# A change to a kernel

A Trainium2 kernel in raw Bass. Each change is traced through the code before it is run; then its result is given, and at the end why.

## The inputs

From the reference program:

~~~python
D_MODEL = 1024
BATCH = 1
SEQ = 256
DEPTH = 2
N_MIXERS = 2
N_ATTN_LAYERS = (DEPTH + 1) // 2
N_SSM_LAYERS = DEPTH // 2
HEAD_DIM = 64
N_HEADS = D_MODEL // (2 * HEAD_DIM)
Q_BLOCK = 128
REL_BUCKETS = 32
REL_MAX_DIST = 128
GROUP_CH = 16
GROUPS = D_MODEL // GROUP_CH
SSM_STATE = 64
SSM_CHUNK = 128
D_FF = 2816
FFN_RESIDUAL = 0.5
PLE_DIM = 256
N_NORMS = 8
RMS_EPS = 1e-6
NEG_INF = -1e30
DEPTH_2 = 1
N_Q_HEADS = 8
N_KV_HEADS = 2
WINDOW = 128
ATT_BLOCK = 128
N_BUCKETS = 32
MAX_DISTANCE = 128
REC_HEADS = 4
REC_KEY_DIM = 128
REC_VAL_DIM = 128
REC_CHUNK = 64
EPS = 1e-6
ATT_Q_W = N_Q_HEADS * HEAD_DIM
ATT_KV_W = N_KV_HEADS * HEAD_DIM
REC_K_W = REC_HEADS * REC_KEY_DIM
REC_V_W = REC_HEADS * REC_VAL_DIM
IN_W = ATT_Q_W + 2 * ATT_KV_W + 2 * REC_K_W + 2 * REC_V_W + 2 * D_MODEL
_drawn_inputs = setup_inputs
def setup_inputs(seed=0):
    out = dict(first_inputs(seed))
    for name, value in second_inputs(seed + 1).items():
        if name != "x":
            out[name + "_2"] = value
    return out
def setup_inputs(seed=0):
    import zlib
    import numpy as np
    out = dict(_drawn_inputs(seed))
    spreads = {}
    factors = {'ssm_lam_re': 64.0,
     'ssm_b_re': 2.856,
     'ssm_b_im': 2.865,
     'ssm_c_re': 2.846,
     'ssm_c_im': 2.875,
     'ssm_b_glu': 8.0,
     'rel_bias_2': 3.139,
     'norm_ffn1_2': 6.564,
     'norm_mix_2': 4.636,
     'attn_sinks_2': 64.0,
     'rec_norm_2': 34.198,
     'norm_ffn2_2': 6.859,
     'norm_ple_2': 64.0,
     'w_ple_gate_2': 2.921}
    for name, (base, spread) in spreads.items():
        noise = np.random.default_rng([zlib.crc32(name.encode()), seed]).standard_normal(out[name].shape)
        drawn = base * np.exp(spread * noise) if base else spread * noise
        out[name] = __import__('jax').numpy.asarray(drawn.astype(out[name].dtype))
    for name, factor in factors.items():
        out[name] = (out[name] * factor).astype(out[name].dtype)
    return out
~~~

## The kernel

This version passes the check below. Parts that the changes do not touch are left out, as marked.

~~~python
import math
from contextlib import ExitStack
import numpy as np
import concourse.bass as bass
from concourse import mybir
D = 1024
S = 256
FF = 2816
NF = FF // 128
U = 2048
HU = U // 2
# ... lines 12 to 18 stand in the diff
NG = 23
MAGIC = 12582912.0
TWO_PI = 6.2831850051879883
FFN_AT = (0, 98, 174, 256, 332, 452)
ATTN_AT, PLE_AT, GLU_AT, MIX_AT = 66, (164, 322, 518), 240, 398
N_HALF = 528
N_SET = 13
POST = (1, 2, 3, 4, 5, 6, 7, 8)
GATED = (4, 6, 8, 12)
PLACED, STORED = 5, 12
# ... lines 29 to 45 stand in the diff
    base = [0]
    for n in per:
# ... lines 48 to 50 left out
n_sq = counts([n + 2 for n in N_SQ1])
n_yg = counts(N_SQ1)
# ... lines 53 to 55 left out
n_gate = counts([2 * int(k in GATED) for k in range(N_SET)])
n_one = counts([1] * N_SET)
n_tr = counts([1 if k == PLACED else 0 if k == STORED else 2 for k in range(N_SET)])
n_ev = counts([0 if k in (PLACED, STORED) else 2 for k in range(N_SET)])
# ... lines 60 to 62 left out
    def wait_ge(self, s, n):
        if self.seen.get(id(s), 0) < n:
            self.seen[id(s)] = n
            self.e.wait_ge(s, n)
class Weave:
# ... lines 68 to 71 left out
    def fill(self, n=1):
        while n and self.tasks:
            t = self.tasks.pop(0)
            if next(t, t) is not t:
                self.tasks.append(t)
                n -= 1
# ... lines 78 to 87 left out
def program(nc, w, rows, cols, pT, b1c, ssm_s, ssm_b, ssm_c, ssm_cc, oh, idn, eo, x, out, scr):
    f32, f32r, i32 = mybir.dt.float32, mybir.dt.float32r, mybir.dt.int32
    ALU, ACT, AX = mybir.AluOpType, mybir.ActivationFunctionType, mybir.AxisListType
    MUL, ADD, SUB, MAX, BYP = ALU.mult, ALU.add, ALU.subtract, ALU.max, ALU.bypass
    ctx = ExitStack()
    with ctx:
        def sb(name, shape, dt=f32):
            return ctx.enter_context(nc.sbuf_tensor(name, shape, dt))
        def sem(name):
            return ctx.enter_context(nc.semaphore(name))
# ... lines 98 to 102 left out
        xhi = sb("xhi", [128, 8, S], f32r)
        xlo = sb("xlo", [128, 8, S], f32r)
        hhi = sb("hhi", [128, 4, S], f32r)
        hlo = sb("hlo", [128, 4, S], f32r)
        wk = sb("wk", [128, 4 * S])
# ... lines 108 to 113 left out
        idt = sb("idt", [128, 128])
# ... lines 115 to 120 left out
        PS = ctx.enter_context(nc.psum_tensor("PS", [128, 8, 512], f32))
# ... lines 122 to 135 left out
        def in128(a):
            return a.rearrange("p (b t) -> p b t", t=128)
# ... lines 138 to 144 left out
        s_raw = [sem(f"s_raw{i}") for i in range(NRAW)]
        s_row = [sem(f"s_row{i}") for i in range(2)]
        l_x = [sem(f"l_x{i}") for i in range(2)]
        l_id, l_b1, l_ct, l_snk, l_lam, l_eo = (sem("l_" + n) for n in ("id", "b1", "ct", "snk", "lam", "eo"))
        l_pr = sem("l_pr")
        l_tab = [sem(f"l_tab{k}") for k in range(2)]
        l_big = [sem(f"l_big{k}") for k in range(2)]
        s_scr = sem("s_scr")
        l_par = sem("l_par")
        l_bc = sem("l_bc")
        l_ca = sem("l_ca")
        l_gb = sem("l_gb")
# ... lines 157 to 162 stand in the diff
        s_phi, s_plo, s_gate, s_gated = (sem(n) for n in ("s_phi", "s_plo", "s_gate", "s_gated"))
        s_g8, s_vv, s_lam, s_lexp, s_qk = (sem(n) for n in ("s_g8", "s_vv", "s_lam", "s_lexp", "s_qk"))
        a_sc, a_add, a_max, a_exp, a_rc, a_at, a_pt, a_aT, a_av, a_sq, a_r, a_on, a_xt, a_oh, a_ol = (
            sem("a_" + n) for n in
            ("sc", "add", "max", "exp", "rc", "at", "pt", "aT", "av", "sq", "r", "on", "xt", "oh", "ol"))
        s_turn, s_aT, s_c0, s_k0, s_k5, s_wT, s_xr, m_gg, m_Sv, m_av2, m_sf = (
            sem(n) for n in ("s_turn", "s_aT", "s_c0", "s_k0", "s_k5", "s_wT", "s_xr", "m_gg", "m_Sv", "m_av2", "m_sf"))
        s_vc, s_gc, s_sin, s_zc, s_zk, s_sp, s_kp, s_kb, s_wt, s_wl, s_cst = (
            sem(n) for n in ("s_vc", "s_gc", "s_sin", "s_zc", "s_zk", "s_sp", "s_kp", "s_kb", "s_wt", "s_wl", "s_cst"))
        s_pt, s_u, s_uv, s_pw, s_z0, s_in, s_st, s_ys, s_gelu, s_ghi, s_glo, s_z1, s_z2, s_sig = (
            sem(n) for n in ("s_pt", "s_u", "s_uv", "s_pw", "s_z0", "s_in", "s_st", "s_ys", "s_gelu", "s_ghi", "s_glo",
                             "s_z1", "s_z2", "s_sig"))
        m_lb, m_lexp, m_aT, m_zero, m_f, m_q, m_aq, m_ak, m_av, m_ii, m_rg, m_sg = (
            sem(n) for n in ("m_lb", "m_lexp", "m_aT", "m_zero", "m_f", "m_q", "m_aq", "m_ak", "m_av", "m_ii", "m_rg", "m_sg"))
# ... lines 177 to 257 left out
        ii = cut(2 * 512).rearrange("p (h n) -> p h n", h=2)
# ... lines 259 to 282 left out
            return a.rearrange("p (g t) -> p g t", t=16)
        def half_(a, u):
# ... lines 285 to 300 stand in the diff
            def weights(v):
                while at[0] <= min((v - 1) // 2 + NRAW, N_HALF // 2 - 1):
                    u = at[0]
                    at[0] += 1
                    if u >= NRAW:
                        q.wait_ge(s_lo, 2 * (u - NRAW) + 2)
                    sp.dma_start(raw[:, u % NRAW, :], w[u]).then_inc(s_raw[u % NRAW], 16)
            def row(i):
                sp.dma_start(gr[:, i % 2, :], rows[i:i + 1, :].to_broadcast([128, D])).then_inc(s_row[i % 2], 16)
            def settle_rows(k):
                weights(LAST[BEFORE[k]] + 4 if k else 3)
                if k in ROW_G1:
                    q.wait_ge(s_yg, n_yg(k, 1))
# ... lines 314 to 317 left out
            def bias_in(k):
                if k:
                    q.wait_ge(s_X, n_x(8, 1))
# ... lines 321 to 327 stand in the diff
                for i, (a, o, n) in enumerate(((0, 0, 256), (256, 128, 128))):
                    src = bass.AP(tensor=scr.tensor, offset=scr.offset + k * 16 * 384 + o, ap=[[1, 128], [384, b_nh[k]], [1, n]])
                    sp.dma_start(big[k][:, :, a:a + n], src).then_inc(l_big[k], 16)
            def ple_in(layer):
                q.wait_ge(s_X, n_x((2, 6, 10)[layer], 1))
                sp.dma_start(pr_t, pT[layer]).then_inc(l_pr, 16)
            sp.dma_start(X[:, 0, :], x[0, 0:128, :]).then_inc(l_x[0], 16)
            row(0)
            sp.dma_start(idt[:, :], idn).then_inc(l_id, 16)
# ... lines 337 to 347 left out
            weights(LAST["v"])
            q.wait_ge(s_xn, n_two(1, 1))
# ... lines 350 to 364 stand in the diff
            weights(LAST["ffn2"] - 1)
            q.wait_ge(s_ys, 1)
# ... lines 367 to 388 left out
        def gpsimd(g):
# ... lines 390 to 400 left out
            def settle(k):
                for h in range(2):
                    if k in POST:
                        q.wait_ge(s_sq, n_sq(k, h, 1))
                        rstd(ms1[k][h], r1[k][h], ss1[k][h], 0, None, 1e-6 / W_OF[k] ** 2, s_r1)
                    q.wait_ge(s_sq, n_sq(k, h))
                    rstd(ms2[k][h], r2[k][h], ss2[k][h], 0, None, 1e-6, s_r2)
# ... lines 408 to 476 left out
        def scalar(a):
            q = Waits(a)
            bg, ahead = Weave(), Ahead()
            def split(v):
                for u in ahead.upto(v):
                    q.wait_ge(s_raw[u // 2 % NRAW], 16 * (u // 2 // NRAW + 1))
                    if u >= NSLOT:
                        q.wait_ge(s_used, u - NSLOT + 1)
                    a.activation(whi[:, u % NSLOT, :], raw[:, u // 2 % NRAW, u % 2 * HU:u % 2 * HU + HU], ACT.Copy).then_inc(s_hi, 1)
            def half_unit(v, n=1):
                split(v + AHEAD)
                bg.fill(n)
            def linear(name, kts, head=1, tail=1, there=None, n_fill=1):
                v0 = LAST[name] - kts + 1
                for ks in groups(kts, head, tail):
                    for k in ks:
                        split(v0 + k + (AHEAD if len(ks) == 1 else 0))
                        if there:
                            there(k)
                    bg.fill(n_fill)
# ... lines 497 to 518 left out
            def evict_hi(k, h):
                if k == STORED:
                    return
                if k == PLACED:
# ... lines 523 to 526 left out
                    for s in range(T):
                        for j in range(2):
                            a.activation(u[32 * s:32 * s + 32, :, j, :], p[32 * j:32 * j + 32, :, :, s], ACT.Copy).then_inc(s_u, 1)
                    return
                for kq in range(2):
                    q.wait_ge(s_tr, n_tr(k, h, kq))
                    p = PS[:, tr_bank(k, h, kq), :].rearrange("p (k t) -> p k t", k=4)
                    a.activation(xhi[:, 4 * kq:4 * kq + 4, 128 * h:128 * h + 128], p, ACT.Copy).then_inc(s_xhi, 1)
            def settle(k, h, mid=-1, end=-1):
                squares(k, h)
                squares2(k, h)
                split(mid)
                evict_hi(k, h)
                split(end)
            def sigmoid(k, h, z):
# ... lines 542 to 567 stand in the diff
                a.activation(phi[:, 0:2, :], pr_t, ACT.Copy).then_inc(s_phi, 1)
            def ple(layer):
                k = (3, 7, 11)[layer]
                v = PLE_AT[layer]
                settle(k, 0, v + 2, v + 3)
                settle(k, 1, v + 5, v + 9)
# ... lines 574 to 580 stand in the diff
                for h in range(i, 8, 2):
                    n = h // 2
# ... lines 583 to 695 left out
            def s5():
                for m in range(2):
# ... lines 698 to 706 left out
                    a.activation(xhi[:, 4 * m:4 * m + 4, :], yg[:, 4 * m:4 * m + 4, :], ACT.Copy).then_inc(s_ghi, 1)
                linear("glu1", 8)
                linear("glu2", 8, tail=6)
                for h in range(2):
# ... lines 711 to 717 stand in the diff
                    half_unit(v0[0])
                    half_unit(v0[0] + 1)
                    v0[0] += 2
                    return v0[0]
# ... lines 722 to 768 left out
                def sliding():
                    for j in range(4):
# ... lines 771 to 793 left out
                        q.wait_ge(a_av, 8 + j + 1)
                        a.activation(hhi[:, j, :], PS[:, 6, 0:S], ACT.Copy).then_inc(a_oh, 1)
# ... lines 796 to 801 stand in the diff
                for j in range(2):
                    q.wait_ge(s_used, pair())
                    a.activation(fq[:, 2 * j:2 * j + 2, :], two(4 + n % 2), ACT.Sigmoid).then_inc(m_sf, 1)
                    n += 1
                for j in range(2):
                    q.wait_ge(s_used, pair())
                    a.activation(qq[:, 2 * j:2 * j + 2, :], two(4 + n % 2), ACT.Copy)
                    a.activation(gg[:, 2 * j:2 * j + 2, :], two(4 + n % 2), ACT.Copy).then_inc(m_q, 1)
                    n += 1
                bg.add(recurrence())
                for j in range(2):
                    q.wait_ge(s_used, pair())
                    a.activation(turned(flat4(aq[:, 2 * j:2 * j + 2, :])), in128(PS[:, 4 + n % 2, :]), ACT.Copy).then_inc(m_aq, 1)
                    n += 1
                half_unit(v0[0])
                q.wait_ge(s_used, v0[0] + 1)
                a.activation(ak, PS[:, 4 + n % 2, 0:S], ACT.Copy).then_inc(m_ak, 1)
                n += 1
                half_unit(v0[0] + 1, 0)
                q.wait_ge(s_used, v0[0] + 2)
                a.activation(av, PS[:, 4 + n % 2, 0:S].rearrange("p (h n) -> p h n", h=2), ACT.Copy).then_inc(m_av, 1)
# ... lines 823 to 834 stand in the diff
                        bg.fill()
                    if j in (4, 6):
# ... lines 837 to 850 stand in the diff
                a.activation(xhi[:, 0:4, :], gg, ACT.Copy).then_inc(m_rhi, 1)
                for j in range(8):
                    split(v0[0] + AHEAD)
                    v0[0] += 1
                    if j < 6:
                        q.wait_ge(m_mg, j + 1)
                        a.activation(m_place[j][0], sgm[j][:, 0, :], ACT.Copy).then_inc(m_phi, 1)
                q.wait_ge(s_used, v0[0])
                for j in (6, 7):
                    q.wait_ge(m_mg, j + 1)
                    a.activation(m_place[j][0], sgm[j][:, 0, :], ACT.Copy).then_inc(m_phi, 1)
# ... lines 862 to 895 left out
        def vector(v):
# ... lines 897 to 899 left out
            def split(u0):
                for u in ahead.upto(u0):
                    q.wait_ge(s_hi, u + 1)
                    i = u % NSLOT
                    src = raw[:, u // 2 % NRAW, u % 2 * HU:u % 2 * HU + HU]
                    v.tensor_tensor(wlo[:, i, :], src, whi[:, i, :].bitcast(f32), SUB).then_inc(s_lo, 1)
            def half_unit(u, n=1):
                split(u + AHEAD)
                bg.fill(n)
            def linear(name, kts, head=1, tail=1, there=None, n_fill=1):
                v0 = LAST[name] - kts + 1
                for ks in groups(kts, head, tail):
                    for k in ks:
                        split(v0 + k + (AHEAD if len(ks) == 1 else 0))
                        if there:
                            there(k)
                    bg.fill(n_fill)
# ... lines 917 to 993 left out
            def evict_lo(k, h):
                if k in (PLACED, STORED):
                    return
                for kq in range(2):
                    q.wait_ge(s_xhi, n_ev(k, h, kq))
                    p = PS[:, tr_bank(k, h, kq), :].rearrange("p (k t) -> p k t", k=4)
                    f = (slice(None), slice(4 * kq, 4 * kq + 4), slice(128 * h, 128 * h + 128))
                    v.tensor_tensor(xlo[f], p, xhi[f].bitcast(f32), SUB).then_inc(s_xlo, 1)
            def settle(k, h, mid=-1, end=-1):
                times_g(k, h)
                add_x(k, h)
                norm(k, h)
                split(mid)
# ... lines 1007 to 1027 stand in the diff
                v.tensor_tensor(plo[:, 0:2, :], pr_t, phi[:, 0:2, :].bitcast(f32), SUB).then_inc(s_plo, 1)
            def ple(layer):
                k = (3, 7, 11)[layer]
                u = PLE_AT[layer]
# ... lines 1032 to 1038 stand in the diff
                nh = b_nh[k]
                q.wait_ge(s_bt, k + 1)
                v.tensor_copy(b_vec[0:nh, :], PS[0:nh, 7, 0:384]).then_inc(s_vec, 1)
# ... lines 1042 to 1045 left out
            def heads(i, seen):
                b0, _, bo = A_BANK[i]
                sc, pr, at = scs[i], prs[i], ats[i]
                for h in range(i, 8, 2):
# ... lines 1050 to 1096 left out
                    hi, lo = o_place[h]
# ... lines 1098 to 1243 left out
            def s5():
# ... lines 1245 to 1282 left out
                for h in range(2):
                    if h:
                        q.wait_ge(s_used, LAST["glu1"] + 1)
                    else:
                        q.wait_ge(s_y, LINEARS.index("glu1") + 1)
# ... lines 1288 to 1290 left out
                for h in range(2):
                    if h:
                        q.wait_ge(s_used, LAST["glu2"] + 1)
                    else:
# ... lines 1295 to 1301 stand in the diff
                    half_unit(v0[0])
                    half_unit(v0[0] + 1)
                    v0[0] += 2
# ... lines 1305 to 1410 left out
                def sliding():
                    for j in range(4):
# ... lines 1413 to 1443 left out
                        q.wait_ge(a_oh, 8 + j + 1)
                        v.tensor_tensor(hlo[:, j, :], PS[:, 6, 0:S], hhi[:, j, :].bitcast(f32), SUB).then_inc(a_ol, 1)
# ... lines 1446 to 1451 stand in the diff
                q.wait_ge(m_lb, 1)
                v.tensor_tensor(lb[:, 4:8], p0, lb[:, 0:4], SUB).then_inc(m_lb, 1)
                v.tensor_tensor(lb[:, 8:12], p1, lb[:, 0:4], SUB).then_inc(m_lb, 1)
# ... lines 1455 to 1476 left out
                pair()
                half_unit(v0[0])
# ... lines 1479 to 1496 stand in the diff
                v.tensor_tensor(xlo[:, 0:4, :], gg, xhi[:, 0:4, :].bitcast(f32), SUB).then_inc(m_rlo, 1)
                for j in range(8):
                    split(v0[0] + AHEAD)
                    v0[0] += 1
                    q.wait_ge(s_used, v0[0])
# ... lines 1502 to 1505 left out
                    if j < 6:
                        q.wait_ge(m_phi, j + 1)
                        v.tensor_tensor(m_place[j][1], sgm[j][:, 0, :], m_place[j][0].bitcast(f32), SUB).then_inc(m_plo, 1)
# ... lines 1509 to 1549 left out
        def tensor(pe):
            q = Waits(pe)
            bg = Weave()
            def mm(o, l, r, start, stop):
                return pe.matmul(o, l, r, start=start, stop=stop)
            def mm_add(o, l, r):
                return pe.matmul(o, l, r, start=False, stop=True, skip_group_check=True)
            def weight(u):
                q.wait_ge(s_lo, u + 1)
                return whi[:, u % NSLOT, :], wlo[:, u % NSLOT, :]
            def run(parts, base, last, by_half=None, between={}, order=None):
                for h, n in order or [(h, n) for h in range(2) for n in range(len(parts))]:
                    if by_half is not None and n == 0:
                        q.wait_ge(s_xlo, n_ev(by_half, h))
                    if (h, n) in between:
                        between[h, n]()
                    u, ahi, alo, first, end = parts[n]
                    hi, lo = weight(u)
                    l_hi, l_lo = ahi[:, 128 * h:128 * h + 128], alo[:, 128 * h:128 * h + 128]
                    for i, (l, r) in enumerate(((l_hi, hi), (l_hi, lo), (l_lo, hi))):
                        for c in range(2):
                            e = mm(PS[:, base + 2 * h + c, :], l, r[:, 512 * c:512 * c + 512], first and i == 0, end and i == 2)
                    if h:
                        e.then_inc(s_used, 1)
                    elif last and n == len(parts) - 1:
                        e.then_inc(s_y, 1)
            def linear(name, acts, base=0, head=1, tail=1, by_half=None, between={}, ready=None, n_fill=1, order=None):
                kts = len(acts)
                v0 = LAST[name] - kts + 1
                for ks in [list(range(kts))] if order else groups(kts, head, tail):
                    at = dict(between) if len(ks) > 1 else {}
                    parts = []
                    for n, k in enumerate(ks):
                        if len(ks) == 1:
                            weight(v0 + k)
                        parts.append((v0 + k, *acts[k], k == 0, k == kts - 1))
                        if ready:
                            at[0, n] = lambda k=k: ready(k)
                    run(parts, base, ks[-1] == kts - 1, by_half if ks[0] == 0 else None, at, order)
                    bg.fill(n_fill)
            def halves(*spans):
                return [(h, n) for h, a, b in spans for n in range(a, b)]
            def half_unit(u, o):
                hi, lo = (a.rearrange("p (k n) -> p k n", k=8) for a in weight(u))
                for k in range(8):
                    mm(o, hi[:, k, :], xhi[:, k, :], k == 0, False)
# ... lines 1596 to 1611 stand in the diff
                if k == STORED:
                    return
                q.wait_ge(l_id, 16)
                if k == PLACED:
                    q.wait_ge(s_wl, 16)
                    q.wait_ge(s_xn, n_two(k, h))
                    b = (4, 6)[h]
                    for i in range(8):
                        e = pe.transpose(PS[:, b + i // 4, 128 * (i % 4):128 * (i % 4) + 128], xn[:, h, 128 * i:128 * i + 128], idt[:, :])
                    e.then_inc(s_tr, 1)
                    return
                if k in (1, 9):
                    q.wait_ge(s_vec, (2, 5)[k // 9])
                for kq in range(2):
                    q.wait_ge(s_xn, n_two(k, h, kq))
                    for i in range(4):
                        e = pe.transpose(PS[:, tr_bank(k, h, kq), 128 * i:128 * i + 128],
                                         xn[:, h, 128 * (4 * kq + i):128 * (4 * kq + i) + 128], idt[:, :])
# ... lines 1630 to 1674 stand in the diff
                at = {(0, 3): lambda: transposed(k, 1)}
                if layer < 2:
                    at[1, 7] = lambda: transposed(k + 1, 0)
                linear(f"gate{layer}", x_acts, 0, by_half=k, between=at, order=halves((0, 0, 4), (1, 0, 2), (0, 4, 8), (1, 2, 8)))
            def bias_tiles(k):
                for _ in range(6):
                    yield
                q.wait_ge(s_xlo, n_ev((0, 8)[k], 1))
                q.wait_ge(l_tab[k], 32)
                mm(PS[0:b_nh[k], 7, 0:384], b_tab[0:32, 0:b_nh[k]], b_oh[0:32, :], True, True).then_inc(s_bt, 1)
# ... lines 1685 to 1731 left out
            def attention():
                transposed(1, 0)
                linear("v", x_acts, 0, by_half=1, between={(0, 4): lambda: transposed(1, 1)},
                       order=halves((0, 0, 6), (1, 0, 2), (0, 6, 8), (1, 2, 8)))
# ... lines 1736 to 1788 left out
            def s5():
# ... lines 1790 to 1814 left out
                linear("glu1", x_acts, 4, ready=lambda k: q.wait_ge(s_glo, k // 4 + 1))
                q.wait_ge(s_gelu, 2)
                linear("glu2", x_acts, 0, tail=6, between={(1, 5): lambda: transposed(6, 0)})
            def mixers():
                u0, done, nb = [MIX_AT], set(), [0]
# ... lines 1820 to 1825 left out
                        q.wait_ge(s, c)
                def pair():
# ... lines 1828 to 1837 stand in the diff
                def recurrence():
                    for i in range(7):
# ... lines 1840 to 1923 left out
                def sliding():
                    for j in range(4):
# ... lines 1926 to 1949 left out
                        for i in range(2):
                            vl = [av[:, c, 64 * i:64 * i + 64] for c in range(2)]
                            o = PS[64 * i:64 * i + 64, 6, :]
                            mm(o[:, 128:256], vl[0], w_TT[:, i, 0:128], True, False)
                            mm(o[:, 128:256], vl[1], w_TT[:, i, 128:256], False, True)
                            e = mm(o[:, 0:128], vl[0], w_TT[:, i, 256:384], True, True)
                        e.then_inc(a_av, 1)
# ... lines 1957 to 1967 stand in the diff
                q.wait_ge(m_f, 8)
                q.wait_ge(m_zero, 1)
                mm(PS[:, 3, 0:S], zero.to_broadcast([128, 128]), fq[:, 0, :], True, True)
# ... lines 1971 to 1978 left out
                hi, lo = weight(u0[0] + 1)
                for h in range(2):
                    o = PS[:, 4 + nb[0] % 2, 128 * h:128 * h + 128]
                    for k in range(8):
                        f = slice(128 * k, 128 * k + 128)
                        l_hi, l_lo = (z[:, k, 128 * h:128 * h + 128] for z in (xhi, xlo))
                        mm(o, l_hi, hi[:, f], k == 0, False)
                        mm(o, l_hi, lo[:, f], False, False)
                        e = mm(o, l_lo, hi[:, f], False, k == 7)
                e.then_inc(s_used, 1)
# ... lines 1989 to 2016 stand in the diff
                    hi, lo = (z.rearrange("p (m k n) -> p m k n", m=2, k=4) for z in weight(u0[0]))
                    u0[0] += 1
# ... lines 2019 to 2061 left out
def pack(i):
    units = []
    def ws(*tiles):
        units.append(np.concatenate([t.reshape(8, 128, 128).transpose(1, 0, 2).reshape(128, HU) for t in tiles], 1))
    def rows_(m, n=1024):
        per = U // n
        k = m.reshape(-1, per, 128, n)
        for j in range(k.shape[0]):
# ... lines 2070 to 2080 stand in the diff
        if l == 0:
            qkv = i["attn_w_qkv"][0]
            rows_(qkv[:, 2 * D:])
# ... lines 2084 to 2090 left out
        rows_(i["ple_w_proj"][l])
        rows_(i["ple_w_gate"][l])
    ffn(i["w_ffn1_in_2"][0], i["w_ffn1_out_2"][0])
# ... lines 2094 to 2099 stand in the diff
    head = lambda h: aq[:, 64 * h:64 * h + 64]
# ... lines 2101 to 2107 stand in the diff
        ws(cut(ga, j), cut(gb, j))
    wa = i["w_att_proj_2"][0].reshape(8, 64, D)
    wa = np.concatenate([wa[h] for n in range(4) for h in (n, n + 4)], 0)
    pairs = [np.concatenate([cut(wa, j), cut(i["w_rec_proj_2"][0], j)], 0) for j in range(8)]
# ... lines 2112 to 2179 left out
~~~

## The check

Each version is built for the chip and then run in the instruction-level simulator with its race detector on. The run must end, and the outputs must be finite and agree with the reference within bounds. A version can fail by a data race, a semaphore race, a deadlock, NaN or inf, wrong values, a read of memory that it has not written, or a refusal by the build. The simulator fills memory that was never written with NaN and refuses most reads of bytes that still belong to an earlier tile.

## Change 1, to the kernel above

~~~diff
--- before.py
+++ after.py
@@ -12,7 +12,8 @@
 NRAW = 2
 NSLOT = 6
 AHEAD = 3
-EARLY = 3
+NA = 4
+NW = NF - NA
 TAIL = 4
 NCH = 64
 T = 4
@@ -29,17 +30,21 @@
 ROW_G1 = {1: 1, 2: 3, 3: 5, 4: 7, 5: 9, 6: 13, 7: 15, 8: 17}
 ROW_G2 = (0, 2, 4, 6, 8, 10, 14, 16, 18, 19, 20, 21, 22)
 ROW_GLU = (11, 12)
-LINEARS = ("ffn0", "v", "wo", "ffn1", "proj0", "gate0", "ffn2", "glu1", "glu2", "ffn3", "proj1", "gate1", "ffn4",
-           "w_out", "ffn5", "proj2", "gate2")
+LINEARS = ("first0", "ffn0", "v", "wo", "first1", "ffn1", "proj0", "gate0", "first2", "ffn2", "glu1", "glu2", "first3", "ffn3",
+           "proj1", "gate1", "first4", "ffn4", "ri", "w_out", "first5", "ffn5", "proj2", "gate2")
 BEFORE = ("", "ffn0", "wo", "ffn1", "gate0", "ffn2", "glu2", "ffn3", "gate1", "ffn4", "w_out", "ffn5", "gate2")
 LO, HI = slice(0, 512), slice(512, D)
 def up_at(n, f):
-    return FFN_AT[n] + (2 * f if f < 2 else 4 + 6 * (f // 2 - 1) + 2 * (f % 2))
+    return FFN_AT[n] + (8, 12)[f - NA] if f < NA + 2 else FFN_AT[n] + 16 + 6 * (f // 2 - 3) + 2 * (f % 2)
 def down_at(n, f):
-    j = f // 2
-    return FFN_AT[n] + (8 + 6 * j if j < NF // 2 - 1 else 64) + f % 2
+    if f < NA:
+        return FFN_AT[n] + 10 + 4 * (f // 2) + f % 2
+    return FFN_AT[n] + (20 + 6 * (f // 2 - 2) if f < NF - 2 else 64) + f % 2
+def nth(n, f):
+    return NW * n + f - NA
 LAST = {f"ffn{n}": down_at(n, NF - 1) for n in range(6)}
-LAST.update(v=ATTN_AT + 7, wo=ATTN_AT + 31, glu1=GLU_AT + 7, glu2=GLU_AT + 15, w_out=MIX_AT + 53)
+LAST.update(ri=MIX_AT + 3, v=ATTN_AT + 7, wo=ATTN_AT + 31, glu1=GLU_AT + 7, glu2=GLU_AT + 15, w_out=MIX_AT + 53)
+LAST.update({f"first{n}": FFN_AT[n] + 7 for n in range(6)})
 LAST.update({f"proj{i}": PLE_AT[i] + 1 for i in range(3)})
 LAST.update({f"gate{i}": PLE_AT[i] + 9 for i in range(3)})
 def counts(per):
@@ -157,6 +162,7 @@
         s_out = sem("s_out")
         s_hi, s_lo, s_used, s_y = (sem(n) for n in ("s_hi", "s_lo", "s_used", "s_y"))
         s_silu, s_hm, s_hhi, s_hlo = (sem(n) for n in ("s_silu", "s_hm", "s_hhi", "s_hlo"))
+        e_silu, e_hm, e_tr, e_hhi, e_hlo = (sem(n) for n in ("e_silu", "e_hm", "e_tr", "e_hhi", "e_hlo"))
         s_sq, s_yg, s_ms, s_r1, s_X, s_r2, s_xn = (sem(n) for n in ("s_sq", "s_yg", "s_ms", "s_r1", "s_X", "s_r2", "s_xn"))
         s_tr, s_xhi, s_xlo, s_mh = (sem(n) for n in ("s_tr", "s_xhi", "s_xlo", "s_mh"))
         s_bt, s_vec = sem("s_bt"), sem("s_vec")
@@ -285,16 +291,13 @@
             return a.rearrange("p (g u t) -> p g u t", u=2, t=16)[:, :, u, :]
         m_place = [(xhi[:, 4 + j, :], xlo[:, 4 + j, :]) for j in range(4)] + [(phi[:, j, :], plo[:, j, :]) for j in range(2)]
         m_place += [(xhi[:, j, :], xlo[:, j, :]) for j in range(2)]
-        M_PAIR = MIX_AT + 38
-        M_OUT = MIX_AT + 46
-        def m_half(j):
-            return MIX_AT + 18 + 2 * (j + (j > 4) + (j > 6) + (j == 4) + (j == 6))
-        def y_ready(q, k, h):
-            name = BEFORE[k]
+        def half_ready(q, name, h):
             if h:
                 q.wait_ge(s_used, LAST[name] + 1)
             else:
                 q.wait_ge(s_y, LINEARS.index(name) + 1)
+        def y_ready(q, k, h):
+            half_ready(q, BEFORE[k], h)
         def sync(sp):
             q = Waits(sp)
             at = [0]
@@ -321,7 +324,7 @@
                 sp.dma_start(b_tab[0:32, 0:b_nh[k]], b_src[k]).then_inc(l_tab[k], 16)
                 sp.dma_start(b_oh[0:32, :], oh).then_inc(l_tab[k], 16)
             def bias_out(k):
-                weights(up_at(4 * k, 5) + 1)
+                weights(FFN_AT[4 * k] + 15)
                 q.wait_ge(s_vec, (2, 5)[k])
                 sp.dma_start(scr[k, 0:b_nh[k], :], b_vec[0:b_nh[k], :]).then_inc(s_scr, 16)
                 q.wait_ge(s_scr, 16 * k + 16)
@@ -350,15 +353,15 @@
             sp.dma_start(lv, ssm_s[2].to_broadcast([128, 256])).then_inc(l_lam, 16)
             settle_rows(2)
             ple_in(0)
-            weights(up_at(1, 0))
+            weights(FFN_AT[1] + 9)
             for i, d in enumerate((z_lre, z_lim, z_ldt, dsk)):
                 sp.dma_start(d, ssm_s[1][i]).then_inc(l_par, 16)
             settle_rows(3)
             settle_rows(4)
-            weights(up_at(2, 0))
+            weights(FFN_AT[2])
             for i, d in enumerate(s_b):
                 sp.dma_start(d, ssm_b[i]).then_inc(l_bc, 16)
-            weights(up_at(2, 2))
+            weights(FFN_AT[2] + 6)
             q.wait_ge(s_tr, n_tr(4, 1))
             for i, d in enumerate(c0):
                 sp.dma_start(d, ssm_c[i]).then_inc(l_bc, 16)
@@ -542,26 +545,45 @@
                 for f in (LO, HI):
                     a.activation(xn[:, h, f], z[:, f], ACT.Sigmoid).then_inc(s_gate, 1)
             def ffn(n):
+                v0 = FFN_AT[n]
+                split(v0 + 7)
+                for h in range(2):
+                    half_ready(q, f"first{n}", h)
+                    if h:
+                        q.wait_ge(e_hm, 2 * n + 1)
+                    else:
+                        q.wait_ge(s_sq, n_sq((0, 2, 4, 6, 8, 10)[n], 1))
+                    a.activation(wk[:, LO], PS[:, 4 + 2 * h, :], ACT.Silu).then_inc(e_silu, 1)
+                    split(v0 + (9, 13)[h])
+                    q.wait_ge(e_tr, 2 * n + h + 1)
+                    a.activation(hhi[:, 0:4, 128 * h:128 * h + 128], in128(PS[:, 4 + 2 * h, :]), ACT.Copy).then_inc(e_hhi, 1)
+                    if h == 0:
+                        split(v0 + 11)
                 def up(f):
-                    F = NF * n + f
                     half_unit(up_at(n, f))
                     half_unit(up_at(n, f) + 1)
-                    if f == 0:
-                        q.wait_ge(s_sq, n_sq((0, 2, 4, 6, 8, 10)[n], 1))
                     q.wait_ge(s_used, up_at(n, f) + 2)
-                    if f >= 2:
-                        q.wait_ge(s_hm, F - 1)
+                    if f >= NA + 2:
+                        q.wait_ge(s_hm, nth(n, f) - 1)
+                    else:
+                        q.wait_ge(e_hm, 2 * n + 2)
                     b = 4 + f % 3
                     a.activation(sg[:, f % 2, :], PS[:, b, 0:S], ACT.Silu).then_inc(s_silu, 1)
-                    q.wait_ge(s_hm, F + 1)
-                    if f >= 4:
-                        q.wait_ge(s_used, down_at(n, f - 4) + 1)
+                    q.wait_ge(s_hm, nth(n, f) + 1)
+                    q.wait_ge(s_used, down_at(n, f - 4) + 1)
                     a.activation(hhi[:, f % 4, :], hf[:, f % 2, :], ACT.Copy).then_inc(s_hhi, 1)
-                for j in range(NF // 2):
+                def down(f):
+                    half_unit(down_at(n, f), 2)
+                for f in range(NA, NA + 2):
+                    up(f)
+                    down(2 * (f - NA))
+                    down(2 * (f - NA) + 1)
+                for j in range(3, NF // 2):
                     up(2 * j)
                     up(2 * j + 1)
-                    for f in (2 * j - 2, 2 * j - 1) if 0 < j <= (NF - TAIL) // 2 else ():
-                        half_unit(down_at(n, f), 2)
+                    if 2 * j < NF - TAIL + 2:
+                        down(2 * j - 2)
+                        down(2 * j - 1)
                 split(down_at(n, NF - 1) + NSLOT - TAIL)
             def ple_start(layer):
                 q.wait_ge(l_pr, 16 * layer + 16)
@@ -574,7 +596,7 @@
                 for h in range(2):
                     y_ready(q, k + 1, h)
                     sigmoid(k + 1, h, flat(2 * h))
-                    settle(k + 1, h, *((v + 10, v + 11), (v + 13, v + 15))[h])
+                    settle(k + 1, h, *((v + 11, v + 13), (v + 15, v + 15))[h])
             def heads(i, seen):
                 b0, b1, bo = A_BANK[i]
                 pr, at, aTi, sc = prs[i], ats[i], aTs[i], scs[i]
@@ -711,7 +733,7 @@
                     q.wait_ge(s_z2, h + 1)
                     sigmoid(6, h, xn[:, h, :])
                     v = FFN_AT[3]
-                    settle(6, h, *((v, v + 1), (v + 3, v + 5))[h])
+                    settle(6, h, *((v + 1, v + 3), (v + 5, v + 5))[h])
             def mixers():
                 v0, done = [MIX_AT], set()
                 def pair():
@@ -796,6 +818,11 @@
                         yield
                 settle(9, 0, MIX_AT + 2, MIX_AT + 3)
                 settle(9, 1, MIX_AT + 4, MIX_AT + 5)
+                for h in range(2):
+                    half_ready(q, "ri", h)
+                    a.activation(ii[:, h, :], PS[:, h, :], ACT.Copy).then_inc(m_ii, 1)
+                    split(MIX_AT + 6 + h)
+                v0[0] += 4
                 q.wait_ge(m_lb, 3)
                 a.activation(lb[:, 4:12], lb[:, 4:12], ACT.Exp).then_inc(m_lexp, 1)
                 n = 0
@@ -823,12 +850,6 @@
                 n += 1
                 v0[0] += 2
                 bg.add(sliding())
-                for c in range(4):
-                    half_unit(v0[0], 2)
-                    v0[0] += 1
-                q.wait_ge(s_used, v0[0])
-                for h in range(2):
-                    a.activation(ii[:, h, :], PS[:, h, :], ACT.Copy).then_inc(m_ii, 1)
                 bg.add(later())
                 for j in range(8):
                     while j < 2 and "d" not in done:
@@ -837,14 +858,14 @@
                         q.wait_ge(s_used, pair())
                         a.activation(sgr[:, j - 4:j - 2, :], two(4 + n % 2), ACT.Sigmoid).then_inc(m_rg, 1)
                         n += 1
-                        bg.fill(4)
+                        bg.fill(5)
                     q.wait_ge(s_used, pair())
                     if j == 0:
                         q.wait_ge(l_big[1], 32)
                         q.wait_ge(m_fs, 10)
                     a.activation(sgm[j], two(4 + n % 2), ACT.Sigmoid).then_inc(m_sg, 1)
                     n += 1
-                    bg.fill(4)
+                    bg.fill(5)
                 done.add("rg")
                 bg.drain()
                 q.wait_ge(m_rec, 2)
@@ -1007,21 +1028,42 @@
                 evict_lo(k, h)
                 split(end)
             def ffn(n):
+                u0 = FFN_AT[n]
+                split(u0 + 7)
+                for h in range(2):
+                    q.wait_ge(e_silu, 2 * n + h + 1)
+                    if h:
+                        q.wait_ge(e_tr, 2 * n + 1)
+                    v.tensor_tensor(wk[:, HI], PS[:, 5 + 2 * h, :], wk[:, LO], MUL).then_inc(e_hm, 1)
+                    split(u0 + (9, 13)[h])
+                    q.wait_ge(e_hhi, 2 * n + h + 1)
+                    t = slice(128 * h, 128 * h + 128)
+                    v.tensor_tensor(hlo[:, 0:4, t], in128(PS[:, 4 + 2 * h, :]), hhi[:, 0:4, t].bitcast(f32), SUB).then_inc(e_hlo, 1)
+                    if h == 0:
+                        split(u0 + 11)
                 def up(f):
-                    F = NF * n + f
                     half_unit(up_at(n, f))
                     half_unit(up_at(n, f) + 1)
-                    q.wait_ge(s_silu, F + 1)
-                    if f >= 2:
-                        q.wait_ge(s_hlo, F - 1)
+                    q.wait_ge(s_silu, nth(n, f) + 1)
+                    if f >= NA + 2:
+                        q.wait_ge(s_hlo, nth(n, f) - 1)
+                    else:
+                        q.wait_ge(e_tr, 2 * n + 2)
                     v.tensor_tensor(hf[:, f % 2, :], PS[:, 4 + f % 3, S:2 * S], sg[:, f % 2, :], MUL).then_inc(s_hm, 1)
-                    q.wait_ge(s_hhi, F + 1)
+                    q.wait_ge(s_hhi, nth(n, f) + 1)
                     v.tensor_tensor(hlo[:, f % 4, :], hf[:, f % 2, :], hhi[:, f % 4, :].bitcast(f32), SUB).then_inc(s_hlo, 1)
-                for j in range(NF // 2):
+                def down(f):
+                    half_unit(down_at(n, f), 2)
+                for f in range(NA, NA + 2):
+                    up(f)
+                    down(2 * (f - NA))
+                    down(2 * (f - NA) + 1)
+                for j in range(3, NF // 2):
                     up(2 * j)
                     up(2 * j + 1)
-                    for f in (2 * j - 2, 2 * j - 1) if 0 < j <= (NF - TAIL) // 2 else ():
-                        half_unit(down_at(n, f), 2)
+                    if 2 * j < NF - TAIL + 2:
+                        down(2 * j - 2)
+                        down(2 * j - 1)
                 split(down_at(n, NF - 1) + NSLOT - TAIL)
             def ple_start(layer):
                 q.wait_ge(s_phi, layer + 1)
@@ -1032,7 +1074,7 @@
                 settle(k, 0, u + 2, u + 3)
                 settle(k, 1, u + 5, u + 9)
                 for h in range(2):
-                    settle(k + 1, h, *((u + 10, u + 11), (u + 13, u + 15))[h])
+                    settle(k + 1, h, *((u + 11, u + 13), (u + 15, u + 15))[h])
             def bias_tiles(k):
                 for _ in range(6):
                     yield
@@ -1295,7 +1337,7 @@
                         q.wait_ge(s_y, LINEARS.index("glu2") + 1)
                     v.tensor_tensor(xn[:, h, :], flat(2 * h), gb, ADD).then_inc(s_z2, 1)
                     u = FFN_AT[3]
-                    settle(6, h, *((u, u + 1), (u + 3, u + 5))[h])
+                    settle(6, h, *((u + 1, u + 3), (u + 5, u + 5))[h])
             def mixers():
                 v0, done = [MIX_AT], set()
                 def pair():
@@ -1446,6 +1488,8 @@
                         yield
                 settle(9, 0, MIX_AT + 2, MIX_AT + 3)
                 settle(9, 1, MIX_AT + 4, MIX_AT + 5)
+                split(MIX_AT + 7)
+                v0[0] += 4
                 p0, p1 = ct[:, 0:4], ct[:, 4:8]
                 q.wait_ge(l_ct, 16)
                 v.tensor_tensor(lb[:, 0:4], p0, p1, MAX).then_inc(m_lb, 1)
@@ -1479,18 +1523,15 @@
                 half_unit(v0[0] + 1, 0)
                 v0[0] += 2
                 bg.add(sliding())
-                for c in range(4):
-                    half_unit(v0[0], 2)
-                    v0[0] += 1
                 bg.add(later())
                 for j in range(8):
                     while j < 2 and "d" not in done:
                         bg.fill()
                     if j in (4, 6):
                         pair()
-                        bg.fill(4)
+                        bg.fill(5)
                     pair()
-                    bg.fill(4)
+                    bg.fill(5)
                 done.add("rg")
                 bg.drain()
                 q.wait_ge(m_rhi, 1)
@@ -1596,16 +1637,6 @@
                     mm(o, hi[:, k, :], xlo[:, k, :], False, False)
                     e = mm(o, lo[:, k, :], xhi[:, k, :], False, k == 7)
                 e.then_inc(s_used, 1)
-            def unit_of_half(u, b, c, h):
-                hi, lo = (a.rearrange("p (k n) -> p k n", k=8) for a in weight(u))
-                t = slice(128 * h, 128 * h + 128)
-                o = PS[:, b, c + 128 * h:c + 128 * h + 128]
-                for k in range(8):
-                    mm(o, hi[:, k, :], xhi[:, k, t], k == 0, False)
-                    mm(o, hi[:, k, :], xlo[:, k, t], False, False)
-                    e = mm(o, lo[:, k, :], xhi[:, k, t], False, k == 7)
-                if h:
-                    e.then_inc(s_used, 1)
             x_acts = [(xhi[:, k, :], xlo[:, k, :]) for k in range(8)]
             p_acts = [(phi[:, k, :], plo[:, k, :]) for k in range(2)]
             def transposed(k, h):
@@ -1630,45 +1661,57 @@
                     e.then_inc(s_tr, 1)
             def ffn(n, first=True):
                 k = (0, 2, 4, 6, 8, 10)[n]
-                def up(f):
+                def turned_half(h):
+                    b = 4 + 2 * h
+                    q.wait_ge(e_hm, 2 * n + h + 1)
+                    for i in range(4):
+                        e = pe.transpose(PS[:, b, 128 * i:128 * i + 128], wk[:, 512 + 128 * i:640 + 128 * i], idt[:, :])
+                    e.then_inc(e_tr, 1)
+                def up(f, between=None):
                     b = 4 + f % 3
-                    if f >= 3:
-                        q.wait_ge(s_hm, NF * n + f - 2)
+                    if f >= NA + 3:
+                        q.wait_ge(s_hm, nth(n, f) - 2)
                     for i in range(2):
-                        if f < EARLY:
-                            unit_of_half(up_at(n, f) + i, b, S * i, 1)
-                        else:
-                            half_unit(up_at(n, f) + i, PS[:, b, S * i:S * i + S])
+                        half_unit(up_at(n, f) + i, PS[:, b, S * i:S * i + S])
+                        if between and i == 0:
+                            between()
                         bg.fill()
                 def part(f):
-                    q.wait_ge(s_hlo, NF * n + f + 1)
+                    if f < NA:
+                        q.wait_ge(e_hlo, 2 * n + 2)
+                    else:
+                        q.wait_ge(s_hlo, nth(n, f) + 1)
                     return down_at(n, f), hhi[:, f % 4, :], hlo[:, f % 4, :], f == 0, f == NF - 1
+                def down(f):
+                    weight(down_at(n, f))
+                    run([part(f)], 0, False)
+                    bg.fill(2)
+                def other_half():
+                    transposed(k, 1)
+                    if k in GATED:
+                        q.wait_ge(s_gated, n_gate(k, 1))
+                    if k == 2:
+                        q.wait_ge(s_yg, n_yg(k, 1))
+                        q.wait_ge(s_sq, n_sq(k, 1, 1))
                 if first:
                     transposed(k, 0)
-                q.wait_ge(s_xlo, n_ev(k, 0))
-                for f in range(EARLY):
-                    if f == 2:
-                        transposed(k, 1)
-                        if k in GATED:
-                            q.wait_ge(s_gated, n_gate(k, 1))
-                        if k == 2:
-                            q.wait_ge(s_yg, n_yg(k, 1))
-                            q.wait_ge(s_sq, n_sq(k, 1, 1))
-                    for i in range(2):
-                        unit_of_half(up_at(n, f) + i, 4 + f % 3, S * i, 0)
-                q.wait_ge(s_xlo, n_ev(k, 1))
-                for j in range(NF // 2):
+                linear(f"first{n}", x_acts, 4, by_half=k, between={(0, 5 if k else 2): other_half, (1, 6): lambda: turned_half(0)},
+                       order=halves((0, 0, 6), (1, 0, 2), (0, 6, 8), (1, 2, 8)), n_fill=0)
+                for f in range(NA, NA + 2):
+                    up(f, (lambda: turned_half(1)) if f == NA else None)
+                    down(2 * (f - NA))
+                    down(2 * (f - NA) + 1)
+                for j in range(3, NF // 2):
                     up(2 * j)
                     up(2 * j + 1)
-                    for f in (2 * j - 2, 2 * j - 1) if 0 < j <= (NF - TAIL) // 2 else ():
-                        weight(down_at(n, f))
-                        run([part(f)], 0, False)
-                        bg.fill(2)
+                    if 2 * j < NF - TAIL + 2:
+                        down(2 * j - 2)
+                        down(2 * j - 1)
                 run([part(f) for f in range(NF - TAIL, NF)], 0, True)
             def ple(layer):
                 k = (3, 7, 11)[layer]
                 q.wait_ge(s_plo, layer + 1)
-                q.wait_ge(s_hm, NF * (1, 3, 5)[layer] + NF)
+                q.wait_ge(s_hm, nth((1, 3, 5)[layer], NF))
                 v0 = PLE_AT[layer]
                 parts = [(v0 + i, *p_acts[i], i == 0, i == 1) for i in range(2)]
                 run(parts, 4, True, None, {(1, 0): lambda: transposed(k, 0)})
@@ -1828,10 +1871,7 @@
                     b = 4 + nb[0] % 2
                     bank_free(nb[0])
                     for i in range(2):
-                        if nb[0] < 2:
-                            unit_of_half(u0[0] + i, b, S * i, 1)
-                        else:
-                            half_unit(u0[0] + i, PS[:, b, S * i:S * i + S])
+                        half_unit(u0[0] + i, PS[:, b, S * i:S * i + S])
                         bg.fill()
                     nb[0] += 1
                     u0[0] += 2
@@ -1957,11 +1997,23 @@
                         yield
                         yield
                 transposed(9, 0)
-                q.wait_ge(s_xlo, n_ev(9, 0))
-                for i in range(4):
-                    unit_of_half(u0[0] + i, 4 + i // 2, S * (i % 2), 0)
-                transposed(9, 1)
-                q.wait_ge(s_xlo, n_ev(9, 1))
+                for h in range(2):
+                    q.wait_ge(s_xlo, n_ev(9, h))
+                    for c in range(4):
+                        hi, lo = weight(u0[0] + c)
+                        for k in range(2):
+                            kt = 2 * c + k
+                            f = slice(512 * k, 512 * k + 512)
+                            l_hi, l_lo = (z[:, kt, 128 * h:128 * h + 128] for z in (xhi, xlo))
+                            mm(PS[:, h, :], l_hi, hi[:, f], kt == 0, False)
+                            mm(PS[:, h, :], l_hi, lo[:, f], False, False)
+                            e = mm(PS[:, h, :], l_lo, hi[:, f], False, kt == 7)
+                        if h:
+                            e.then_inc(s_used, 1)
+                    if h == 0:
+                        e.then_inc(s_y, 1)
+                        transposed(9, 1)
+                u0[0] += 4
                 for _ in range(4):
                     pair()
                 q.wait_ge(l_eo, 16)
@@ -1989,28 +2041,15 @@
                 nb[0] += 1
                 u0[0] += 2
                 bg.add(sliding())
-                for c in range(4):
-                    hi, lo = weight(u0[0])
-                    u0[0] += 1
-                    for k in range(2):
-                        kt = 2 * c + k
-                        f = slice(512 * k, 512 * k + 512)
-                        for h in range(2):
-                            l_hi, l_lo = (z[:, kt, 128 * h:128 * h + 128] for z in (xhi, xlo))
-                            mm(PS[:, h, :], l_hi, hi[:, f], kt == 0, False)
-                            mm(PS[:, h, :], l_hi, lo[:, f], False, False)
-                            e = mm(PS[:, h, :], l_lo, hi[:, f], False, kt == 7)
-                    e.then_inc(s_used, 1)
-                    bg.fill(2)
                 bg.add(later())
                 for j in range(8):
                     while j < 2 and "d" not in done:
                         bg.fill()
                     if j in (4, 6):
                         pair()
-                        bg.fill(4)
+                        bg.fill(5)
                     pair()
-                    bg.fill(4)
+                    bg.fill(5)
                 done.add("rg")
                 bg.drain()
                 for j in range(8):
@@ -2070,11 +2109,16 @@
             units.append(k[j].transpose(1, 0, 2).reshape(128, U))
     def ffn(w_in, w_out):
         down = w_out.reshape(NF // 2, 256, D)
-        for j in range(NF // 2):
-            for f in (2 * j, 2 * j + 1):
-                ws(w_in[:, 128 * f:128 * f + 128], w_in[:, FF + 128 * f:FF + 128 * f + 128])
-            if j:
-                rows_(down[j - 1])
+        def up(f):
+            ws(w_in[:, 128 * f:128 * f + 128], w_in[:, FF + 128 * f:FF + 128 * f + 128])
+        rows_(np.concatenate([w_in[:, 0:128 * NA], w_in[:, FF:FF + 128 * NA]], 1))
+        for j in range(2):
+            up(NA + j)
+            rows_(down[j])
+        for j in range(3, NF // 2):
+            up(2 * j)
+            up(2 * j + 1)
+            rows_(down[j - 1])
         rows_(down[NF // 2 - 1])
     for l in range(2):
         ffn(i["ffn_w_in"][l, 0], i["ffn_w_out"][l, 0])
@@ -2094,6 +2138,7 @@
     w = i["w_in_2"][0]
     aq, ak, av, rq, rf, ri, rg, ga, gb = np.split(w, np.cumsum([512, 128, 128, 512, 512, 512, 512, 1024]), axis=1)
     cut = lambda m, j: m[:, 128 * j:128 * j + 128]
+    rows_(ri, 512)
     for m in (rf, rq):
         for j in range(2):
             ws(cut(m, 2 * j), cut(m, 2 * j + 1))
@@ -2101,7 +2146,6 @@
     for j in range(2):
         ws(*(np.concatenate([head(n), head(n + 4)], 1) for n in (2 * j, 2 * j + 1)))
     ws(ak, av)
-    rows_(ri, 512)
     for j in range(8):
         if j in (4, 6):
             ws(cut(rg, j - 4), cut(rg, j - 3))
~~~

### Trace

1. Hunks in diff order.
- Constants: `NA = 4`, `NW = 18`, and `EARLY` goes.
- `LINEARS` gains `first0..5` and `ri`. `up_at`, `down_at`, `nth` and `LAST` are remade.
- Five semaphores `e_*` are added. `half_ready` is added, and `M_PAIR`, `M_OUT` and `m_half` go.
- `sync`: four `weights` calls are rewritten.
- `scalar` and `vector`: a token-major start of `ffn` (banks 4 to 7, `wk`, `hhi`, `hlo`), new settle splits in `ple` and `s5`, and `ri` moved first in `mixers`.
- `tensor`: `unit_of_half` goes; `linear(first)`, `turned_half` and `other_half` come; `ri` uses banks 0 and 1.
- Fills of 4 become 5. `pack` reorders the weights.

2. Half-unit map. `first` takes offsets 0..7. `up_at` gives 8 for f=4, 12 for f=5, 16 for f=6, 18 for f=7, 22 for f=8 and 60 for f=21. `down_at` gives 10, 11, 14, 15 for f=0..3, 20 for f=4, 57 for f=17, 62 and 63 for f=18 and 19, 64 and 65 for f=20 and 21. All 66 offsets occur once. The loop condition `2 * j < 20` stops `down` after j=9, that is f=17, and the final run takes 18..21. `pack` emits four units of [gate 512 | up 512], up 4, down[0], up 5, down[1], then up, up, down[j-1] for j=3..10, then down[10]. The orders agree.

3. Shapes. `first` writes `PS[:, 4 + 2h + c]`, so gate is bank 4 or 6 and up is bank 5 or 7. `PS[:, 5 + 2 * h, :]` times `wk[:, LO]` has one PSUM input. The transposes read f32 `wk[:, 512+128i:640+128i]`, the type and identity used for `xn`. `in128` makes [128,4,128], matching `hhi[:, 0:4, t]`. All are legal and place feature tile i in slot i.

4. Can bank 4 be transposed over while the gate is still read? `turned_half(0)` waits `e_hm >= 2n+1`, which follows `e_silu`. ACT's silu waited `s_y` for `first{n}`, raised at (0,7), so the product is ordered after the matmuls as well. For h=1, `s_used >= LAST+1` does that work.

5. Bank reuse. up(4) writes bank 5, whose reader signalled e_hm 2n+1, awaited at (1,6). up(5) writes bank 6 after `down(0)`, where `part` waits `e_hlo >= 2n+2`; both evictions of bank 6 precede that count. up(6) writes bank 4, covered by the same wait. up(7) returns to bank 5 and waits `nth-2 = 18n+1`, the product of f=4. During (1,n) TensorE is in banks 6 and 7 while ACT and DVE read 4 and 5. The collision rule (the Trainium skill's PSUM page, by bank and quadrant) is kept.

6. Bank 7 is also written by `bias_tiles`. It yields six times. `first` has `n_fill=0`; up(4) gives 2 fills and down(0), down(1) give 4, so the matmul comes at the seventh fill, in up(5). `turned_half(1)` already waited e_hm 2n+2, the last read of bank 7. DVE makes the same count: its seventh fill follows `split(FFN+15)`. SP needs `s_lo >= FFN+16` before its `s_vec` wait, and that split supplies it. No cycle.

7. `wk`. h=0 silu waits `s_sq`; h=1 silu waits e_hm 2n+1. DVE rewrites HI for h=1 after e_tr 2n+1. If `sg` and `hf` share `wk` (their definitions are left out), up(4) and up(5) wait e_hm 2n+2 and e_tr 2n+2, so the sharing is safe. f=6 waits 18n+1 on s_hm and s_hlo, the users of slot 0. Closed for either layout.

8. `hhi` slots. f=4 overwrites slot 0 after `s_used >= FFN+11`, f=5 after FFN+12, f=6 after FFN+15, f=8 after FFN+21. Each is the matching down's count. `ple` waits `nth(.., NF) = 18(n+1)`, every hm of that FFN.

9. Weight slots. ACT `split(v0+7)` needs s_used v0+2, given by (1,0) and (1,1), which need only s_xlo for h=1. `split(9)` needs v0+4, `split(11)` needs v0+6, reached before (1,6) stalls for e_hm, which DVE gives before its own split(9). `split(13)` needs v0+8, already required by `half_ready` for h=1. up(4) then waits v0+10; TensorE gets there after e_hm 2n+2. No circular wait.

10. Does `other_half` at (0,5) starve? TensorE first needs units v..v+4, so `settle(k,1)` must split v+4 at `mid`, before the eviction that waits on transposed(k,1). In `ple` and `s5` mid is now v+5, needing s_used v, true once the previous linear's h=1 is done. The h=0 end at v+3 needs s_used v-2, while the (1,7) or (1,5) transposes leave v-1. For k=0 the position is 2. The settle calls of k=2 and k=10 are left out, so their mids cannot be checked.

11. SP at FFN2. `weights(F+6)` needs s_lo F+6, given by mid v+5, and has loaded through F+9 before it waits `s_tr` of (4,1), which needs only units to F+4. The `F+9` threshold of FFN1 needs s_lo F+10, supplied inside `ffn(1)` without SP's later loads.

12. `first` must not overwrite unread y. `other_half` keeps the gated and k=2 waits before (1,0), and (1,0) itself waits `s_xlo` for h=1. Formerly bank 6 was written just after transposed(k,1) with no eviction wait; now that wait precedes banks 6 and 7, so it is stricter.

13. `ri`. `rows_(ri, 512)` makes two units of four k-tiles, two per half-unit, as `kt = 2c+k` reads. h=0 goes to bank 0 and raises `s_y`; `LINEARS` places `ri` after ffn4. h=1 goes to bank 1 and raises s_used to MIX+4 = LAST+1. ACT split(MIX+5) needs s_used MIX; split(6) and split(7) need MIX+1 and MIX+2, from h=1. Pairs start at MIX+4 on all three engines, and bank 4 is written after `s_xlo` of (9,1).

14. Could transposed(9,1) land on bank 0, now holding `ri`? `tr_bank` is left out. For k=1 the same kind of transpose already runs beside `v` in banks 0 and 1, and k=1 and 9 share the s_vec wait of bank 7. That points away from bank 0 without proving it. What `ii` aliases at its earlier write is also left out.

15. Fills in mixers. Each engine drops 8 (four of 2) and gains 1 at each of 10 places, so they stay aligned. `m_ii` still reaches 2, now earlier. Removed names have no printed user.

16. Forecast: no printed line leads to a failure. The riskiest new access is up(5) writing bank 6 over the transposed h=1 products; `q.wait_ge(e_hlo, 2 * n + 2)` in `part` closes it. Remaining risk is the unseen mids for k=2 and k=10 (a hang) and the unseen bank or alias around `ri`. The version is expected to pass.

Verdict before the run: it passes the check (chance of passing: 77 in 100).

### Result

The version passed the check. It also gave the right result on a Trainium2 chip.

## Why change 1 passed

A near version deadlocked:

~~~text
DeadlockException: Deadlock detected!
simulate(): machine quiescent with 49 timeline(s) still parked — deadlock:
  core 0 I-10122: parked on SemWait { wait: SyncWait { sync_type: semaphore, id: 124, ant_name: Some("s_lo"), wait_mode: sem_ge_imm, wait_value: Some(179), wait_reg: None }, receive_overhead_ns: 29 }
  core 0 I-1812: parked on SemWait { wait: SyncWait { sync_type: semaphore, id: 143, ant_name: Some("s_tr"), wait_mode: sem_ge_imm, wait_value: Some(19), wait_reg: None }, receive_overhead_ns: 8 }
~~~

From that version to this one:

~~~diff
--- before.py
+++ after.py
@@ -597,5 +597,5 @@
                     y_ready(q, k + 1, h)
                     sigmoid(k + 1, h, flat(2 * h))
-                    settle(k + 1, h, *((v + 10, v + 11), (v + 13, v + 15))[h])
+                    settle(k + 1, h, *((v + 11, v + 13), (v + 15, v + 15))[h])
             def heads(i, seen):
                 b0, b1, bo = A_BANK[i]
@@ -734,5 +734,5 @@
                     sigmoid(6, h, xn[:, h, :])
                     v = FFN_AT[3]
-                    settle(6, h, *((v, v + 1), (v + 3, v + 5))[h])
+                    settle(6, h, *((v + 1, v + 3), (v + 5, v + 5))[h])
             def mixers():
                 v0, done = [MIX_AT], set()
@@ -1075,5 +1075,5 @@
                 settle(k, 1, u + 5, u + 9)
                 for h in range(2):
-                    settle(k + 1, h, *((u + 10, u + 11), (u + 13, u + 15))[h])
+                    settle(k + 1, h, *((u + 11, u + 13), (u + 15, u + 15))[h])
             def bias_tiles(k):
                 for _ in range(6):
@@ -1338,5 +1338,5 @@
                     v.tensor_tensor(xn[:, h, :], flat(2 * h), gb, ADD).then_inc(s_z2, 1)
                     u = FFN_AT[3]
-                    settle(6, h, *((u, u + 1), (u + 3, u + 5))[h])
+                    settle(6, h, *((u + 1, u + 3), (u + 5, u + 5))[h])
             def mixers():
                 v0, done = [MIX_AT], set()
~~~

The tightest place is the start of `linear(f"first{n}", ...)`. For every k but 0, TensorE consumes units v to v+4 for h=0 and calls `other_half`, which issues `transposed(k, 1)`, only at (0, 5). `evict_hi(k, 1)` on the Scalar engine waits for those transposes, so unit v+4 must be split at the `mid` of `settle(k, 1)`. Splitting it at `end` is too late.

In the near version `ple(0)` used `(v + 13, v + 15)` for h=1. With `PLE_AT` 164, mid stops at unit 177, so `s_lo` stops at 178. TensorE at (0, 4) needs unit 178, hence the printed `s_lo` wait for 179. The other printed wait, `s_tr` for 19, is the first transpose of (4, 1): 16 for k=0 to 3, 2 for (4, 0), then 1. It is likely `evict_hi`. Each side holds what the other needs.

Here mid is `v + 15`, unit 179, which needs `s_used` 174. The h=1 pass of `gate0` gives that without `transposed(4, 1)`. `s5` had the same shape with `(v + 3, v + 5)` at `FFN_AT[3]`; that hang alone was not run. The deciding rule, that a split must precede the eviction whose transposes need it, comes from the code; the message confirms it.

The trace in hindsight. The forecast was right. Step 10 decided it: "must split v+4 at `mid`, before the eviction" is exactly what the near version broke. Step 10 left the mids of k=2 and k=10 open, and step 14 argued about the left-out `tr_bank` only by likeness to k=1 and left the alias of `ii` open. The simulator pass shows no hang and no detected race there. The right result on a chip agrees, without showing which left-out line is responsible. Step 7 avoided guessing by covering both layouts of `sg` and `hf`.

To carry over. When a change moves a transpose to a later unit of a matmul loop, recount how many weight units TensorE consumes before it. Check that both splitting engines prepare those units before their own wait on that transpose.
